# A change to a kernel

A Trainium2 kernel in Tile. Each change is traced through the code before it is run; then its result is given, and at the end why.

## The inputs

From the reference program:

~~~python
D_MODEL = 1024
BATCH = 1
SEQ = 128
DEPTH = 2
DEC_BATCH = 1
DEC_SEQ = 256
PAST_LEN = 128
GRID_W = 64
N_MIXERS = 2
N_S5_LAYERS = (DEPTH + 1) // 2
N_LRU_LAYERS = DEPTH // 2
S5_GROUP = 16
S5_GROUPS = D_MODEL // S5_GROUP
S5_STATE = 64
LRU_WIDTH = D_MODEL
LRU_BLOCKS = 16
LRU_BLOCK = LRU_WIDTH // LRU_BLOCKS
LRU_C = 8.0
CONV_W = 4
CONV_LEFT = 2
D_FF = 2816
ALPHA = (2.0 * DEPTH) ** 0.25
BETA = (8.0 * DEPTH) ** -0.25
LN_EPS = 1e-5
F32 = jnp.float32
kernel_name = "hybrid_s5_rglru_macaron_diffusion_step"
~~~

The reference program's inputs, by name, type and shape:

~~~text
x_prompt: float32 [1, 128, 1024]
x_sample: float32 [1, 256, 1024]
c: float32 [1, 1024]
state_s5: float32 [1, 1, 2, 2, 64, 64]
state_lru: float32 [1, 1, 2, 1024]
c_ctx: float32 [1024]
ada_w: float32 [2, 1024, 9216]
ada_b: float32 [2, 9216]
ln_g: float32 [2, 3, 1024]
ln_b: float32 [2, 3, 1024]
ffn_w_up: float32 [2, 2, 1024, 5632]
ffn_w_down: float32 [2, 2, 2816, 1024]
s5_w_in: float32 [1, 1024, 1024]
s5_a_re: float32 [1, 2, 64, 64]
s5_a_im: float32 [1, 2, 64, 64]
s5_log_dt: float32 [1, 2, 64]
s5_b_re: float32 [1, 64, 64, 16]
s5_b_im: float32 [1, 64, 64, 16]
s5_c_re: float32 [1, 64, 16, 64]
s5_c_im: float32 [1, 64, 16, 64]
s5_d: float32 [1, 1024]
s5_w_glu: float32 [1, 1024, 2048]
lru_w_in: float32 [1, 1024, 2048]
lru_conv_w: float32 [1, 4, 1024]
lru_conv_b: float32 [1, 1024]
lru_w_a: float32 [1, 2, 16, 64, 64]
lru_b_a: float32 [1, 2, 1024]
lru_w_x: float32 [1, 2, 16, 64, 64]
lru_b_x: float32 [1, 2, 1024]
lru_lambda: float32 [1, 2, 1024]
lru_w_out: float32 [1, 1024, 1024]
~~~

## The kernel

This version passes the check below. Parts that the changes do not touch are left out, as marked.

~~~python
from contextlib import ExitStack
import numpy as np
import concourse.bass as bass
from concourse import mybir
F32 = mybir.dt.float32
F32R = mybir.dt.float32r
I32 = mybir.dt.int32
ET = mybir.EngineType
AF = mybir.ActivationFunctionType
OP = mybir.AluOpType
PSUM = bass.MemoryType.PSUM
DRAM = bass.MemoryType.DRAM
D = 1024
NP, NS = 128, 256
N = NP + NS
KT = 8
FT = 22
ALPHA = 4.0 ** 0.25
EPS = 1e-5
Q = 8
NC_ = 49
ADA_BUFS = 3
ADA_VEC = [(0, 2, 2)] + [(1, s, kind) for s in range(3) for kind in range(3)]
NX = N + 4
CP = 64
LAG = 22
OSV = 1, 1, 1, 1, 0, 0, 0, 0
PRO = 3
AHEAD = 7
SK = 0
ADAS = 4, 2
STG = 5
COLS = ((0, NP, 0), (NP, N, 1))
def vw(t, off, dims, p0=0, np_=None):
    ps, n = t.ap[0]
    n = n if np_ is None else np_
    return bass.AP(t.tensor, t.offset + p0 * ps + off, [[ps, n]] + [list(d) for d in dims])
def backbone(ctx, tc, a, o):
    nc = tc.nc
    V, S, G, PE = nc.vector, nc.scalar, nc.gpsimd, nc.tensor
    def pool(name, bufs=1, **k):
        return ctx.enter_context(tc.tile_pool(name=name, bufs=bufs, **k))
    def phase(st, name, side="left"):
        return st.enter_context(tc.tile_pool(name=name, bufs=1, side=side, reuse_waits="tile"))
# ... lines 45 to 56 left out
    def psum():
        return mmp.tile([128, 512], F32, name="mm", tag="mm")
    def psaux():
        return aux.tile([128, 512], F32, name="aux", tag="aux")
    def wtile():
        return scr.tile([128, N], F32, name="w", tag="w", bufs=4)
    cond = const.tile([128, KT, 38], F32, name="cond")
    G.memset(cond, 0.0)
    cs = sml.tile([128, KT, 2], F32, name="cs", tag="gs")
    nc.sync.dma_start(cs, a["cond"])
    mod = {}
    for l in range(2):
        for s in range(3):
            mod[l, s] = const.tile([128, 3, KT, 2], F32, name=f"mod{l}{s}")
    def ada_chunks():
        for l in range(2):
            for s in range(3):
                groups = [[(0, tp), (1, tp)] for tp in range(4)] if (l, s) == (0, 0) else \
                    [[(kind, tp) for tp in range(4)] for kind in (0, 1)]
                for group in groups + [[(2, tp) for tp in range(4)]]:
                    if (l, s, group[0][0]) in ADA_VEC:
                        vec_todo.extend((l, s, group[0][0], t) for t in range(KT))
                        continue
                    for j in range(len(group)):
                        for kh in range(2):
                            yield l, s, group, j, kh
# ... lines 83 to 90 left out
    def ada_room(pool, bufs):
        assert not any(x[2] for x in ada_loaded)
        ada_extra[:] = pool, bufs, 0
    def ada_load(cap=99, q=nc.gpsimd):
        while ada_todo and len(ada_loaded) < min(cap, ADA_BUFS + ada_extra[1]):
            extra = ada_extra[2] < ada_extra[1]
            pool = ada_extra[0] if extra else adp
            w = pool.tile([128, 4, 256], F32, name="adaw", tag="adaw", bufs=ada_extra[1] if extra else ADA_BUFS)
            ada_extra[2] += extra
            c = ada_todo.pop(0)
            l, s, group, j, kh = c
            kind, tp = group[j]
            q.dma_start(w, a["ada_w"][l, s, kind * 4 + tp, kh])
            ada_loaded.append((c, w, extra))
    def ada_fill(n=1, load=True, bank=psaux, flush=True):
        for _ in range(n):
# ... lines 107 to 120 left out
            if kh == 1:
                if j == 0:
                    ada_acc[1] = evp.tile([128, 256], F32, name="adae", tag="adae")
# ... lines 124 to 128 left out
    def vec_pool():
        st = ExitStack()
        vec[3] = vp = phase(st, "vec")
        vec[:2] = vp.tile([128, 2, D], F32, name="cb"), adp.tile([128, 512], mybir.dt.bfloat16, name="dump", tag="adaw", bufs=ADA_BUFS)
        nc.sync.dma_start(vec[0], bass.AP(a["condr"].tensor, 0, [[0, 128], [1, 2 * D]]))
        S.activation(vec[0], vec[0], AF.Silu)
        return st
    def ada_vec():
# ... lines 137 to 141 left out
        if t == 0:
            vec[2] = vec[3].tile([128, KT, 2, 2], F32, name="part", tag="part")
# ... lines 144 to 149 left out
        if t == KT - 1:
# ... lines 151 to 153 left out
            ada_done.update((l, s, kind, tp) for tp in range(4))
    def ada_flush(bank=psaux):
        while ada_pend:
            l, s, group, ev = ada_pend.pop(0)
            ps = bank()
            n = len(group)
            for c in range(2):
                PE.matmul(ps[:, 8 * c:8 * c + 8], ev[:, 128 * c:128 * c + 128], sel, start=True, stop=True)
            t = lambda k, tp: k * 8 + tp * 2
            t0, dt = t(*group[0]), t(*group[1]) - t(*group[0])
            V.tensor_tensor(vw(mod[l, s], 2 * t0, [[2, 2], [2 * dt, n], [1, 2]]), vw(ps, 0, [[8, 2], [2, n], [1, 2]]),
                            vw(ada_b, (l * 3 + s) * 24 + t0, [[1, 2], [dt, n], [0, 2]]), op=OP.add)
            ada_done.update((l, s, *x) for x in group)
    def ada_need(l, s, kinds=(0, 1, 2), tps=range(4), flush=True):
        while True:
            need = [x for x in ((l, s, k, t) for k in kinds for t in tps) if x not in ada_done]
            if not need or not flush and ada_pend:
                return
            if need[0][:3] in ADA_VEC:
                ada_vec()
            elif any((l, s, *x) in need for p in ada_pend for x in p[2] if p[:2] == (l, s)) or not ada_loaded:
                ada_flush()
            else:
                ada_fill(load=ada_extra[0] is None)
                if ada_extra[0] is not None:
                    ada_load(len(ada_loaded) + len(ada_todo) - 48, q=nc.sync)
    def load_const(name):
        t = const.tile(list(a[name].shape), F32, name="c_" + name)
        nc.sync.dma_start(t, a[name])
        return t
# ... lines 184 to 190 left out
    r = act.tile([128, KT, N], F32, name="r")
    def load_x(*ks):
        for k in ks:
            nc.sync.dma_start(r[:, k, :], a["x"][k])
    load_x(0, 1)
    zero = const.tile([1, 32], F32R, name="zero")
    G.memset(zero.bitcast(F32), 0.0)
    omean = const.tile([128, 1], F32, name="omean")
    G.memset(omean, 1.0 / D)
    hh = act.tile([128, KT, 392], F32R, name="hh")
    hl = act.tile([128, KT, 392], F32R, name="hl")
    lag = const.tile([128, 6, KT], F32, name="lag")
    lab = const.tile([128, 6, KT], F32, name="lab")
    def fetched(src, n):
        raw = rawp.tile([128, 1024], F32, name="raw", tag="raw")
        nc.sync.dma_start(raw[:, :n], src)
        return raw
    def split_raw(raw, n, E=S):
        hi = hip.tile([128, 1024], F32R, name="hi", tag="hi")
        lo = lop.tile([128, 1024], F32R, name="lo", tag="lo")
        if E is S:
            S.activation(hi[:, :n], raw[:, :n], AF.Copy)
        else:
            E.tensor_copy(hi[:, :n], raw[:, :n])
        V.tensor_tensor(lo[:, :n], raw[:, :n], hi[:, :n], op=OP.subtract)
        return hi, lo
    def stream(src, n):
        return split_raw(fetched(src, n), n)
    def mm3(ps, w, c, xh, xl, start, stop):
        hi, lo = w
        PE.matmul(ps, hi[:, c:c + 128], xh, start=start, stop=False)
        PE.matmul(ps, hi[:, c:c + 128], xl, start=False, stop=False)
        PE.matmul(ps, lo[:, c:c + 128], xh, start=False, stop=stop)
    def load_pairs(srcs):
        return [[stream(src[:, kh * 1024:kh * 1024 + 1024], 1024) for src in srcs] for kh in range(2)]
    def pairs(w, n, xh, xl, at={}):
        ps = [(psum(), psum()) for _ in w[0]]
        for k in range(KT):
            if k in at:
                at[k]()
            for i, t in enumerate(w[k // 4]):
                if (k, i) in at:
                    at[k, i]()
                for ag in range(2):
                    mm3(ps[i][ag][:, :n], t, k % 4 * 256 + ag * 128, xh[:, k, :n], xl[:, k, :n], k == 0, k == KT - 1)
        return ps
    def load_singles(srcs):
        return [stream(src, 1024) for src in srcs]
    def singles(w, n, xh, xl, at={}):
        ps = [psum() for _ in w]
        for k in range(KT):
            if k in at:
                at[k]()
            for i, t in enumerate(w):
                mm3(ps[i][:, :n], t, k * 128, xh[:, k, :n], xl[:, k, :n], k == 0, k == KT - 1)
        return ps
    def params(i, t0=0, t1=KT, out=None):
        m = mod[divmod(i, 3)]
        if out is None:
            out = (sml.tile([128, KT, 2], F32, name="gs", tag="gs"), sml.tile([128, KT, 2], F32, name="bs", tag="bs"))
# ... lines 251 to 260 left out
    def split_act(src, k, n):
        S.activation(hh[:, k, :n], src, AF.Copy)
        V.tensor_tensor(hl[:, k, :n], src, hh[:, k, :n], op=OP.subtract)
    def modulate(k, gs, bs):
        h = wtile()
        for c0, c1, g in COLS:
            S.activation(h[:, c0:c1], r[:, k, c0:c1], AF.Identity, bias=bs[:, k, g:g + 1], scale=gs[:, k, g:g + 1])
        split_act(h, k, N)
    class Norm:
        def __init__(self, i):
            self.i = i
            self.sums = (scr.tile([128, N], F32, name="sum1", tag="sum1", bufs=1),
                         scr.tile([128, N], F32, name="sum2", tag="sum2", bufs=1))
            self.last = []
            self.st = ExitStack()
            if i < 5:
# ... lines 277 to 279 left out
                self.ph = pp.tile([128, KT, NX], F32R, name="ph")
                self.pl = pp.tile([128, KT, NX], F32R, name="pl")
# ... lines 282 to 285 left out
        def add(self, m):
# ... lines 287 to 290 left out
            else:
                sq = wtile()
                S.activation(sq, r[:, m, :], AF.Square)
                if self.i == 5 and m == KT - 1:
                    self.last = [(r[:, m, :], sq)]
                    return
                V.tensor_tensor(s1, s1, r[:, m, :], op=OP.add)
                V.tensor_tensor(s2, s2, sq, op=OP.add)
            if self.i < 5:
                w = wtile()
                for c0, c1, g in COLS:
                    S.activation(w[:, c0:c1], r[:, m, c0:c1], AF.Copy, scale=self.gs[:, m, g:g + 1])
                S.activation(self.ph[:, m, :N], w, AF.Copy)
                V.tensor_tensor(self.pl[:, m, :N], w, self.ph[:, m, :N], op=OP.subtract)
        def pre(self, load, group, srcs, n, then, early):
            srcs = [srcs[j:j + n] for j in range(0, len(srcs), n)]
            w, ps = [load(srcs[0])], []
            for j in range(len(srcs)):
                if j + 1 < len(srcs):
                    w.append(load(srcs[j + 1]))
                ps = ps + group(w[j], NX, self.ph, self.pl, {0: {4: self.stats}, 1: {4: self.spread}}.get(j, {}))
            nxt = load(then)
            early(ps)
            self.rest()
            return ps, nxt
        def stats(self):
            st = psaux()
            terms = [self.sums, *self.last]
            PE.matmul(st[:, 0:6], vw(zero, 0, [[0, 128]]), zero[:, 0:6], start=True, stop=False)
            for e, t in enumerate(terms):
                for j in range(2):
                    for c in range(3):
                        PE.matmul(st[:, j * 3 + c:j * 3 + c + 1], t[j][:, 128 * c:128 * c + 128], omean,
                                  start=False, stop=e == len(terms) - 1 and (j, c) == (1, 2))
            t = lambda n, w=3: sml.tile([128, w], F32, name=n, tag=n)
            mv, t3, nv, yn = t("mv", 6), t("t3"), t("nv"), t("yn", 6)
            y3, nm = yn[:, 0:3], yn[:, 3:6]
            E = V if self.i == 5 else G
# ... lines 329 to 334 left out
            for _ in range(3):
                E.tensor_tensor(t3, y3, y3, op=OP.mult)
                E.tensor_tensor(t3, t3, nv, op=OP.mult)
                if E is V:
                    V.scalar_tensor_tensor(y3, t3, 1.5, y3, op0=OP.add, op1=OP.mult)
                    continue
# ... lines 341 to 344 left out
            hi, lo = (sml.tile([128, 6], F32R, name=n, tag=n) for n in ("sthi", "stlo"))
# ... lines 346 to 348 left out
        def spread(self):
            self.rs = scr.tile([128, N], F32, name="rs", tag="rs", bufs=1)
            self.ms = scr.tile([128, N], F32, name="ms", tag="ms", bufs=1)
            for j, dst in enumerate((self.rs, self.ms)):
                ps = psaux()
                for c in range(3):
                    for e, v in enumerate(self.stat):
                        PE.matmul(ps[:, c * 128:c * 128 + 128], vw(v, 3 * j + c, [[0, 128]]), identr,
                                  start=e == 0, stop=e == 1)
                S.activation(dst, ps[:, :N], AF.Copy)
        def rest(self):
            i = self.i
            for k in range(KT):
                V.tensor_tensor(r[:, k, :], r[:, k, :], self.rs, op=OP.mult)
                V.tensor_tensor(r[:, k, :], r[:, k, :], self.ms, op=OP.add)
                modulate(k, self.gs, self.bs)
                G.tensor_scalar(r[:, k, :], r[:, k, :], lag[:, i, k:k + 1], lab[:, i, k:k + 1],
                                op0=OP.mult, op1=OP.add)
        def final(self):
            i = self.i
            on = {k: G if k in (2, 5) else V for k in range(KT)}
            scale = lambda k: on[k].tensor_tensor(r[:, k, :], r[:, k, :], self.rs, op=OP.mult)
            with tc.manual_schedule(engines={ET.DVE, ET.Activation, ET.Pool}):
                scale(0)
                scale(2)
                scale(1)
                for k in (0, 1, 3, 2, 4, 6, 5, 7):
                    if k > 2:
                        scale(k)
                    on[k].tensor_tensor(r[:, k, :], r[:, k, :], self.ms, op=OP.add)
                    S.activation(r[:, k, :], r[:, k, :], AF.Identity, bias=ln_b[:, i, k:k + 1],
                                 scale=ln_g[:, i, k:k + 1])
                    nc.sync.dma_start(o["y"][k], r[:, k, :])
        def apply(self, ps):
            gw = sml.tile([128, 4], F32, name="gw", tag="gw", bufs=4)
            V.tensor_copy(gw, ps[:, N:NX])
            t = wtile()
            V.tensor_tensor(t, ps[:, :N], self.rs, op=OP.mult)
            for c0, c1, g in COLS:
                V.scalar_tensor_tensor(t[:, c0:c1], self.ms[:, c0:c1], gw[:, g:g + 1], t[:, c0:c1],
                                       op0=OP.mult, op1=OP.add)
            return t, (gw[:, 2:3], gw[:, 3:4])
        def close(self):
            self.st.close()
    def ffn(i, splits, prev, side, before_last=None, first=None):
# ... lines 394 to 396 left out
        gate = sml.tile([128, KT, 2], F32, name="gate", tag="gate")
        nf0 = sum(splits[:1])
        zs = []
        def finish(z):
            zh = zp.tile([128, N], F32R, name="zh", tag="zh", bufs=max(splits))
            zl = zp.tile([128, N], F32R, name="zl", tag="zl", bufs=max(splits))
            S.activation(zh, z, AF.Copy)
            V.tensor_tensor(zl, z, zh, op=OP.subtract)
            zs.append((zh, zl))
        def evac(pa, pg):
            sl = scr.tile([128, N], F32, name="sl", tag="sl")
            z = wtile()
            S.activation(sl, pg[:, :N], AF.Silu)
            V.tensor_tensor(z, sl, pa[:, :N], op=OP.mult)
            finish(z)
        def evac_pre(pa, pg):
            sl = scr.tile([128, N], F32, name="sl", tag="sl")
            tg, bg = prev.apply(pg)
            ta, ba = prev.apply(pa)
            for c0, c1, g in COLS:
                S.activation(sl[:, c0:c1], tg[:, c0:c1], AF.Silu, bias=bg[g])
            for c0, c1, g in COLS:
                V.scalar_tensor_tensor(ta[:, c0:c1], ta[:, c0:c1], ba[g], sl[:, c0:c1], op0=OP.add, op1=OP.mult)
            finish(ta)
        with ExitStack() as st:
            f0 = 0
            up = lambda f: a["up"][l, s, f]
            for si, nf in enumerate(splits):
                zs.clear()
                f = f0
                if si == 0:
                    if prev is None:
                        f = 3
                        pss = first(lambda kh: [stream(up(j)[:, kh * 1024:kh * 1024 + 1024], 1024) for j in range(f)])
# ... lines 431 to 433 left out
                    else:
                        zp = phase(st, f"z{i}")
                        f = 3
                        pss, w = prev.pre(load_pairs, pairs, [up(j) for j in range(f)], 1, [up(f)],
                                          lambda pss: evac_pre(*pss[0]))
                        for ps in pss[1:]:
                            evac_pre(*ps)
                        prev.close()
                        evac(*pairs(w, N, hh, hl)[0])
                        f += 1
                while f < f0 + nf:
                    w = load_pairs([up(f)])
                    if not ada_loaded:
                        ada_load(q=nc.sync)
                    evac(*pairs(w, N, hh, hl, {k: side for k in (0, 2, 4, 6)[:SK if i and f + 1 == f0 + nf else 4]})[0])
                    f += 1
                if si == 0:
                    ada_need(l, s3)
                    G.tensor_scalar(gate, mod[l, s3][:, 2], 0.5, None, op0=OP.mult)
                if si == last:
                    if before_last is not None:
                        before_last()
                    norm = Norm(i)
                for m in range(KT):
                    ps = psum()
                    ws = [stream(a["down"][l, s, m, :, (f0 + k0) * 128:(f0 + min(k0 + 8, nf)) * 128],
                                 (min(k0 + 8, nf) - k0) * 128) for k0 in range(0, nf, 8)]
# ... lines 461 to 464 left out
                    for c0, c1, g in COLS:
                        V.scalar_tensor_tensor(r[:, m, c0:c1], ps[:, c0:c1], gate[:, m, g:g + 1], r[:, m, c0:c1],
                                               op0=OP.mult, op1=OP.add)
                    if si == last:
                        norm.add(m)
                f0 += nf
        return norm
    etd = dram.tile([16, 128, 1024], F32, name="etd")
    gd = dram.tile([16, 128, 1024], F32, name="gd")
    kd = dram.tile([2048, 240], F32, name="kd")
    td = dram.tile([128, 64, 128], F32, name="td")
    ud = dram.tile([KT, Q, 16, 8, NC_], F32, name="ud")
    yd = dram.tile([KT, Q, 16, 8, NC_], F32, name="yd")
    a8 = const.tile([128, 2, 2, 64], F32, name="a8")
    PI2 = (1.5703125, 4.837512969970703125e-4, 7.54978995489188e-8)
    MAGIC = 12582912.0
    def vexp(out, x, k, p):
        V.tensor_scalar(x, x, -87.0, 88.0, op0=OP.max, op1=OP.min)
        V.tensor_scalar(k, x, 1.4426950408889634, MAGIC, op0=OP.mult, op1=OP.add)
        V.tensor_scalar(k, k, MAGIC, None, op0=OP.subtract)
# ... lines 485 to 490 left out
        V.tensor_tensor(p, p, x, op=OP.mult)
        V.tensor_tensor(p, p, x, op=OP.mult)
        V.tensor_tensor(p, p, x, op=OP.add)
        V.tensor_scalar(p, p, 1.0, None, op0=OP.add)
        V.tensor_scalar(k, k, MAGIC + 127.0, None, op0=OP.add)
        V.tensor_scalar(k.bitcast(I32), k.bitcast(I32), 23, None, op0=OP.logical_shift_left)
        V.tensor_tensor(out, p, k, op=OP.mult)
    def s5_tables(gp_):
        par = gp_.tile([128, 192], F32, name="s5par")
        nc.sync.dma_start(par, a["s5a"])
        dsk = gp_.tile([128, 16], F32, name="s5dsk")
        nc.sync.dma_start(dsk, a["s5d"])
        mask = gp_.tile([128, 16], F32, name="s5mask")
        nc.sync.dma_start(mask, a["s5mask"])
        are, aim, ldt = par[:, 0:64], par[:, 64:128], par[:, 128:192]
        dt, mag, ang, kq, rr, z, sn, cs, t0, t1 = [gp_.tile([128, 64], F32, name=f"s5t{j}") for j in range(10)]
        vexp(dt, ldt, t0, t1)
        V.tensor_tensor(z, dt, are, op=OP.mult)
        vexp(mag, z, t0, t1)
        V.tensor_tensor(ang, dt, aim, op=OP.mult)
        yield
        V.tensor_scalar(t0, ang, 2.0 / np.pi, MAGIC, op0=OP.mult, op1=OP.add)
        V.tensor_scalar(kq, t0, MAGIC, None, op0=OP.subtract)
# ... lines 514 to 516 left out
        V.tensor_tensor(z, rr, rr, op=OP.mult)
        V.tensor_scalar(t0, z, -1.9515295891e-4, 8.3321608736e-3, op0=OP.mult, op1=OP.add)
        V.tensor_tensor(t0, t0, z, op=OP.mult)
        V.scalar_tensor_tensor(t0, t0, -1.6666654611e-1, z, op0=OP.add, op1=OP.mult)
        V.tensor_tensor(t0, t0, rr, op=OP.mult)
        V.tensor_tensor(sn, t0, rr, op=OP.add)
        V.tensor_scalar(t0, z, 2.443315711809948e-5, -1.388731625493765e-3, op0=OP.mult, op1=OP.add)
        V.tensor_tensor(t0, t0, z, op=OP.mult)
        V.scalar_tensor_tensor(t0, t0, 4.166664568298827e-2, z, op0=OP.add, op1=OP.mult)
        V.tensor_tensor(t0, t0, z, op=OP.mult)
        V.scalar_tensor_tensor(t0, z, -0.5, t0, op0=OP.mult, op1=OP.add)
        V.tensor_scalar(cs, t0, 1.0, None, op0=OP.add)
        V.tensor_scalar(t0, kq, 0.25, -0.375, op0=OP.mult, op1=OP.add)
        V.tensor_scalar(t0, t0, MAGIC, None, op0=OP.add)
        V.tensor_scalar(t0, t0, MAGIC, None, op0=OP.subtract)
        V.scalar_tensor_tensor(kq, t0, -4.0, kq, op0=OP.mult, op1=OP.add)
        V.tensor_scalar(t0, kq, 2.0, None, op0=OP.is_equal)
        V.tensor_scalar(t1, kq, 0.0, None, op0=OP.is_equal)
        V.tensor_tensor(t1, t1, t0, op=OP.subtract)
        V.tensor_scalar(t0, kq, 3.0, None, op0=OP.is_equal)
        V.tensor_scalar(ang, kq, 1.0, None, op0=OP.is_equal)
        V.tensor_tensor(ang, ang, t0, op=OP.subtract)
        V.tensor_tensor(rr, sn, t1, op=OP.mult)
        V.tensor_tensor(z, cs, ang, op=OP.mult)
        V.tensor_tensor(rr, rr, z, op=OP.add)
        V.tensor_tensor(z, cs, t1, op=OP.mult)
        V.tensor_tensor(t0, sn, ang, op=OP.mult)
        V.tensor_tensor(z, z, t0, op=OP.subtract)
        pw = gp_.tile([128, 2, 9, 64], F32, name="s5pw", tag="gch", bufs=2)
# ... lines 546 to 550 left out
        tp = gp_.tile([128, 2, 640], F32, name="s5tp")
        tq = gp_.tile([128, 640], F32, name="s5tq")
        def cmul(outr, outi, ar, ai, br, bi, dims):
            p = [vw(tp, j * 640, dims) for j in range(2)]
            V.tensor_tensor(p[0], ar, br, op=OP.mult)
            V.tensor_tensor(p[1], ai, bi, op=OP.mult)
            V.tensor_tensor(outr, p[0], p[1], op=OP.subtract)
            V.tensor_tensor(p[0], ar, bi, op=OP.mult)
            V.tensor_tensor(p[1], ai, br, op=OP.mult)
            V.tensor_tensor(outi, p[0], p[1], op=OP.add)
        for h in (1, 2, 4):
            P = lambda ri, e: vw(pw, ri * 576 + e * 64, [[64, h], [1, 64]])
            B = lambda ri: vw(pw, ri * 576 + h * 64, [[0, h], [1, 64]])
            cmul(P(0, h + 1), P(1, h + 1), P(0, 1), P(1, 1), B(0), B(1), [[64, h], [1, 64]])
        V.tensor_tensor(t0, are, are, op=OP.mult)
        V.tensor_tensor(t1, aim, aim, op=OP.mult)
        V.tensor_tensor(t0, t0, t1, op=OP.add)
# ... lines 568 to 570 left out
        V.tensor_tensor(t0, mag, are, op=OP.mult)
        V.tensor_tensor(t1, ang, aim, op=OP.mult)
        V.tensor_tensor(t0, t0, t1, op=OP.add)
        V.tensor_tensor(sn, t0, dt, op=OP.mult)
        V.tensor_tensor(t0, ang, are, op=OP.mult)
        V.tensor_tensor(t1, mag, aim, op=OP.mult)
        V.tensor_tensor(t0, t0, t1, op=OP.subtract)
        V.tensor_tensor(cs, t0, dt, op=OP.mult)
# ... lines 579 to 582 left out
        pe = gp_.tile([128, 2, 8, 64], F32, name="s5pe")
        pg = gp_.tile([128, 2, 10, 64], F32, name="s5pg")
# ... lines 585 to 592 left out
        def build_e(ch):
            g0 = ch * 4
            bc = gp_.tile([128, 4, 64], F32, name="s5bc", tag="bc", bufs=2)
            nc.sync.dma_start(bc, a["s5bc"][ch])
            ncr = gp_.tile([128, 64], F32, name="s5ncr", tag="ncr")
            V.tensor_scalar(ncr, bc[:, 2, :], -1.0, None, op0=OP.mult)
            bb = gp_.tile([128, 2, 80], F32, name="s5bb", tag="bb", bufs=2)
# ... lines 600 to 604 left out
            E = gp_.tile([128, 4, 2, 128], F32, name="s5E", tag="ech")
# ... lines 606 to 610 left out
        def build_g(ch, bc, ncr):
            g0 = ch * 4
            Gt = gp_.tile([128, 4, 2, 160], F32, name="s5G", tag="gch", bufs=2)
# ... lines 614 to 626 left out
        def store_e(ch, E):
            eo = gp_.tile([128, 1024], F32, name="s5eo", tag="eo")
            for j in range(2):
                pt = psum()
                for b in range(4):
                    PE.transpose(pt[:, b * 128:b * 128 + 128], E[:, j * 2 + b // 2, b % 2, :], ident)
                S.activation(eo[:, j * 512:j * 512 + 512], pt, AF.Copy)
                yield
            nc.gpsimd.dma_start(etd[ch], eo)
        def taps(ch, bb, Gt):
            kx = (psum(), psum())
            for ri in range(2):
                for d in range(2):
                    for q in range(4):
                        PE.matmul(kx[d][32 * q:32 * q + 32, 0:128], bb[64 * d:64 * d + 64, ri, q * 16:q * 16 + 32],
                                  Gt[64 * d:64 * d + 64, q, ri, 32 * d:32 * d + 128],
                                  start=ri == 0, stop=ri == 1, tile_position=(64 * d, 32 * q))
            ks = gp_.tile([128, 240], F32, name="s5ks", tag="ks")
            S.activation(ks[:, 0:128], kx[1][:, 0:128], AF.Copy)
            S.activation(ks[:, 128:240], kx[0][:, 16:128], AF.Copy)
            V.tensor_tensor(ks[:, 112:128], ks[:, 112:128], kx[0][:, 0:16], op=OP.add)
            V.scalar_tensor_tensor(ks[:, 112:128], mask, dsk[:, ch:ch + 1], ks[:, 112:128], op0=OP.mult, op1=OP.add)
            nc.gpsimd.dma_start(kd[ch * 128:ch * 128 + 128], ks)
# ... lines 650 to 671 left out
        def side():
            c[0] += 1
            if gen[0] is None and c[0] > slots:
                return
            if c[1] < n and (c[0] * n >= (c[1] + 1) * slots or c[1] < soon and c[0] % 2 == 0):
                c[1] += 1
                (ada_vec if c[1] <= nvec else ada_fill)()
            elif gen[0] is not None:
                with tc.high_priority(offset=-120):
                    next(gen[0], None)
# ... lines 682 to 684 left out
    def s5(i, prev):
        l, s3 = divmod(i, 3)
        with ExitStack() as st:
            sa = phase(st, "s5a")
            Ut = sa.tile([128, 64 * NC_ + 16], F32, name="s5U")
            G.memset(Ut[:, 64 * NC_:], 0.0)
            U = Ut[:, :64 * NC_].rearrange("p (g c) -> p g c", c=NC_)
            ucols = lambda g, w=CP: Ut[:, g * NC_:g * NC_ + w]
            def stage():
                return sa.tile([128, Q, NC_], F32, name="s5stg", tag="stg", bufs=STG)
# ... lines 695 to 697 left out
            def proj(ms, ps, pre):
                for m, p in zip(ms, ps):
# ... lines 700 to 708 left out
                    if pre:
                        S.activation(stg[:, :, 17:49], ins, AF.Identity, bias=b[1])
                    else:
                        S.activation(stg[:, :, 17:49], ins, AF.Copy)
                    nc.scalar.dma_start(by_channel(ud, m), stg)
            def place(ms):
                for m in ms:
                    nc.gpsimd.dma_start(U[:, m * 8:m * 8 + 8, :].rearrange("p g c -> p (g c)"), by_place(ud, m))
            ps, nxt = prev.pre(load_singles, singles, [sin(j) for j in range(6)], 2, [sin(6), sin(7)],
                               lambda ps: proj(range(3), ps, True))
            proj((3,), ps[3:4], True)
            prev.close()
            with ExitStack() as st2:
                sp = phase(st2, "s5b")
                init = sp.tile([128, 128], F32, name="s5init")
                nc.gpsimd.dma_start(init, a["s5s0"])
                sb = sp.tile([128, 50, 2, 64], F32, name="s5sb")
                G.memset(sb[:, 0], 0.0)
                def on_act(o, i):
                    S.activation(o, i, AF.Copy)
                def inputs(b):
                    if b < 4:
                        et = early[b]
                    else:
                        et = rawp.tile([128, 1024], F32, name="raw", tag="raw")
                        nc.sync.dma_start(et, etd[b])
                    px = psum()
                    for g in range(4):
                        for ri in range(2):
# ... lines 738 to 747 left out
                def steps(E, g0, n):
                    for k in range(32):
                        f0, ns = (k, 2) if k < 16 else (17 + k, 1)
                        av = lambda j: vw(a8, j * 128 + g0, [[0, ns], [64, 2], [1, n]])
                        sv = lambda o, d: vw(sb, f0 * 128 + g0 + o, [[17 * 128, ns], [d, 2], [1, n]])
                        new = wtile if E is V else (lambda: sp.tile([128, 4 * n], F32, name="s5p", tag="p", bufs=2))
                        p1, p2 = (vw(new(), 0, [[2 * n, ns], [n, 2], [1, n]]) for _ in range(2))
                        yield E.tensor_tensor(p1, av(0), sv(0, 64), op=OP.mult)
                        yield E.tensor_tensor(p2, av(1), sv(64, -64), op=OP.mult)
                        yield E.tensor_tensor(sv(128, 64), sv(128, 64), p1, op=OP.add)
                        yield E.tensor_tensor(sv(128, 64), sv(128, 64), p2, op=OP.add)
                al = {}
                def al_tiles():
                    for m in range(8):
                        p_, tag = ((hip, "hi"), (lop, "lo"))[m % 2]
                        al[m] = p_.tile([128, 1024], F32R, name="al", tag=tag).bitcast(F32)
                def align(copy, m, c0, n, s0, dr, d):
                    copy(vw(al[m], c0, [[1, n], [8 * NC_, 2], [NC_, 8]], 64 * d, 64),
                         vw(sb, s0 * 128 + m * 8, [[128 * dr, n], [64, 2], [1, 8]], 64 * d, 64))
                def twice(py, g, n):
                    return vw(py, g * NC_, [[512 - CP - g * NC_, 2], [1, n]])
                def direct(m):
                    py = psum() if m < 6 else psaux()
                    tt = rawp.tile([128, 1024], F32, name="raw", tag="raw")
                    nc.sync.dma_start(tt.rearrange("p (g c) -> p g c", c=128), td[:, m * 8:m * 8 + 8, :])
                    PE.matmul(py, vw(zero, 0, [[0, 128]]), vw(zero, 0, [[0, 512]]), start=True, stop=False)
                    for g in range(8):
                        PE.matmul(twice(py, g, NC_), tt[:, g * 128:g * 128 + 128],
                                  vw(Ut, (m * 8 + g) * NC_, [[0, 2], [1, NC_]]), start=False, stop=False)
                    return py
                def outputs(m, py, gt):
                    for g in range(8):
                        for ri in range(2):
                            c0 = ((g % 4) * 2 + ri) * 128
                            PE.matmul(twice(py, g, NC_), gt[g // 4][:, c0:c0 + 128],
                                      vw(al[m], (ri * 8 + g) * NC_, [[0, 2], [1, NC_]]), start=False,
                                      stop=g == 7 and ri == 1)
                    Y = sp.tile([128, 8, NC_], F32, name="s5Y", tag="Y", bufs=3)
                    S.activation(Y, vw(py, 0, [[NC_, 8], [1, NC_]]), AF.Gelu_apprx_tanh)
                    nc.scalar.dma_start(by_place(yd, m), Y.rearrange("p g c -> p (g c)"))
                def fetch(m):
                    yc = stage()
                    nc.sync.dma_start(yc, by_channel(yd, m))
                    return yc.rearrange("p t c -> p (t c)")
                with tc.manual_schedule(engines={ET.Pool}):
# ... lines 793 to 797 left out
                    with tc.manual_schedule(engines={ET.DVE, ET.Activation, ET.SP}):
                        py, yc = {}, {}
                        def first_part(m):
                            align(on_act, m, 0, 34, 0, 1, 0)
                            align(on_act, m, 0, 16, 15, -1, 1)
                        def second_part(m):
                            copy = on_act if m < 3 else V.tensor_copy
                            align(copy, m, 34, 15, 34, 1, 0)
                            align(copy, m, 16, 33, 49, -1, 1)
                        def split(m, e):
                            if e == 0:
                                S.activation(hh[:, m, :392], yc[m], AF.Copy)
                            else:
                                V.tensor_tensor(hl[:, m, :392], yc[m], hh[:, m, :392], op=OP.subtract)
# ... lines 812 to 814 left out
                            for _, g0, n in blocks:
                                if b * 4 + 4 == g0 + n:
                                    part = lambda t, o: vw(t, o + g0, [[64, 2], [1, n]])
                                    on_act(part(sb, 17 * 128), part(init, 0))
                        for m in range(8):
                            py[m] = direct(m)
                        ada_room(early[4], 4)
                        ada_load(6, nc.sync)
                        first, second, third = (steps(*x) for x in blocks)
                        for j in range(128 + 4 * LAG):
                            if j < 128:
                                next(first)
                            if j >= 4 * LAG:
# ... lines 828 to 835 left out
                        for part, m in ((f, 0), (f, 1), (f, 2), (s_, 0), (s_, 1), (y, 0), (s_, 2), (f, 3), (f, 4), (y, 1),
                                        (s_, 3), (y, 2), (f, 5), (s_, 4), (y, 3), (f, 6), (f, 7), (s_, 5), (y, 4),
                                        (s_, 6), (y, 5), (s_, 7), (y, 6), (y, 7)):
                            part(m)
                            if part is y:
                                ws += [fetched(x, 1024) for x in ahead[:2]]
                                ahead = ahead[2:]
                                for k in (m,) if m < 0 else (m - 1,) if m < 7 else (6, 7):
                                    if k >= 0 and k not in yc:
                                        yc[k] = fetch(k)
                                if m > 2:
                                    split(m - 3, 0)
                                    split(m - 3, 1)
                                for j in {5: (0,), 6: (1, 2)}.get(m, ()):
                                    glu_w.append(split_raw(ws[16 + j], 1024))
                                if m in (2, 3):
                                    ada_fill(ADAS[m - 2], False, psum, False)
                        nc.gpsimd.dma_start(o["s5"], sb[:, 16])
                        for j, m in ((3, 5), (4, 6), (5, 7)):
# ... lines 855 to 861 left out
        with ExitStack() as st:
            sg_ = phase(st, "s5g")
            norm = None
            def evac(m, pa, pg):
                sg = sg_.tile([128, 392], F32, name="sg", tag="sg", bufs=2)
                S.activation(sg, pg[:, :392], AF.Sigmoid)
                V.tensor_tensor(sg, sg, pa[:, :392], op=OP.mult)
                for c0, cn, k0, g in ((0, 16, 0, 0), (128, 32, 17, 1)):
                    rv = vw(r, m * N + c0, [[Q, cn], [1, Q]])
                    V.scalar_tensor_tensor(rv, vw(sg, k0, [[1, cn], [NC_, Q]]), gate[:, m, g:g + 1], rv,
                                           op0=OP.mult, op1=OP.add)
            side = beside(8 + 4 * 2, 0)
            for m0, n, ks in ((0, 3, range(8)), (3, 1, (0, 2, 4, 6)), (4, 1, (0, 2, 4, 6)), (5, 1, ()), (6, 1, ()), (7, 1, ())):
                if m0 == 0:
                    w = [glu_w[:3], glu_w[3:]]
                else:
                    w = load_pairs([a["s5glu"][m0 + j] for j in range(n)])
                pss = pairs(w, 392, hh, hl, {k: side for k in ks})
                if m0 == 0:
                    ada_need(l, s3)
                if m0 == 4:
                    norm = Norm(i)
                for j, ps in enumerate(pss):
                    evac(m0 + j, *ps)
                for m in {4: (0, 1, 2), 5: (3, 4), 6: (5, 6), 7: (7,)}.get(m0, ()):
                    norm.add(m)
        return norm
    lrp = {}
    lst = ExitStack()
    def lru_params():
        lp = phase(lst, "lrup", side="right")
        par = lp.tile([128, 4, 2, KT], F32, name="lpar")
        nc.sync.dma_start(par, a["lrupar"])
        cw = lp.tile([128, 5, KT], F32, name="lcw")
        nc.sync.dma_start(cw, a["lruconv"])
        lam = par[:, 0]
        t = [lp.tile([128, 2, KT], F32, name=f"lt{j}") for j in range(4)]
        s4, n8 = lp.tile([128, 2, KT], F32, name="ls4"), lp.tile([128, 2, KT], F32, name="ln8")
        V.tensor_scalar(t[0], lam, -1.0, None, op0=OP.mult)
        V.tensor_tensor(t[1], lam, t[0], op=OP.min)
        vexp(t[1], t[1], t[2], t[3])
        V.tensor_scalar(t[2], t[1], 2.0, None, op0=OP.add)
        V.reciprocal(t[2], t[2])
        V.tensor_tensor(t[1], t[1], t[2], op=OP.mult)
        V.tensor_tensor(t[2], t[1], t[1], op=OP.mult)
# ... lines 907 to 910 left out
        V.tensor_tensor(t[3], t[3], t[1], op=OP.mult)
        V.tensor_scalar(t[0], t[0], 0.0, None, op0=OP.max)
        V.scalar_tensor_tensor(t[0], t[3], 2.0, t[0], op0=OP.mult, op1=OP.add)
        V.tensor_scalar(s4, t[0], 4.0, None, op0=OP.mult)
        V.tensor_scalar(n8, t[0], -8.0, None, op0=OP.mult)
        lrp.update(par=par, cw=cw, s4=s4, n8=n8)
    def lru(i, prev):
# ... lines 918 to 922 left out
        xc = la.tile([128, KT, N], F32, name="lxc")
        gt = la.tile([128, KT, N], F32, name="lgt")
        fin = la.tile([128, 2, KT], F32, name="lfin")
        lin = lambda m: a["lruin"][m // 2, :, (m % 2) * 1024:(m % 2) * 1024 + 1024]
        lout = lambda m: a["lruout"][m // 2, :, (m % 2) * 1024:(m % 2) * 1024 + 1024]
        def conv(m, t, b=None):
            if b is not None:
                for c0, c1, g in COLS:
                    S.activation(t[:, c0:c1], t[:, c0:c1], AF.Identity, bias=b[g])
            S.activation(xc[:, m], t[:, :N], AF.Identity, bias=cw[:, 4, m:m + 1], scale=cw[:, 2, m:m + 1])
        def taps(m, t):
            x = xc[:, m]
            for k in (0, 1, 3):
                for c0, c1, _ in COLS:
                    lo, hi = c0 + max(0, 2 - k), c1 - max(0, k - 2)
                    V.scalar_tensor_tensor(x[:, lo:hi], t[:, lo + k - 2:hi + k - 2], cw[:, k, m:m + 1], x[:, lo:hi],
                                           op0=OP.mult, op1=OP.add)
        R, GI, W, LW = {}, {}, {}, {}
        def gate_weights(m):
            LW[m] = rawp.tile([128, 2, 2, 2, 128], F32, name="raw", tag="raw")
            nc.sync.dma_start(LW[m], a["lruw"][m])
        def gates(mm):
            for d in range(2):
                R[mm, d] = lb.tile([128, N], F32, name="lR", tag="lR", bufs=11)
                GI[mm, d] = lb.tile([128, N], F32, name="lG", tag="lG", bufs=11)
                for ax, (dst, bias) in enumerate(((R[mm, d], ba), (GI[mm, d], bx))):
                    ps = psum()
                    PE.matmul(ps[:, :N], LW[mm // 2][:, mm % 2, d, ax, :], xc[:, mm], start=True, stop=True)
                    S.activation(dst, ps[:, :N], AF.Sigmoid, bias=bias[:, d, mm:mm + 1])
            for d in range(2):
                G.tensor_tensor(GI[mm, d], GI[mm, d], xc[:, mm], op=OP.mult)
        def decay(mm):
            for d in range(2):
                W[mm, d] = lb.tile([128, N], F32, name="lW", tag="lW", bufs=5) if d else xc[:, mm]
                A = R[mm, d]
                S.activation(W[mm, d], A, AF.Tanh, scale=s4[:, d, mm:mm + 1])
            for d in range(2):
                A = R[mm, d]
                S.activation(A, A, AF.Exp, scale=n8[:, d, mm:mm + 1])
        def root(mm):
            for d in range(2):
                S.activation(W[mm, d], W[mm, d], AF.Sqrt)
        def scan(mm):
            w, A, B = ([x[mm, d] for d in range(2)] for x in (W, R, GI))
            for d in range(2):
                V.scalar_tensor_tensor(w[d], A[d], 1.0, w[d], op0=OP.add, op1=OP.mult)
            for d in range(2):
                V.tensor_tensor(B[d], B[d], w[d], op=OP.mult)
            for c0, c1, g in COLS:
                for d in range(2):
                    h = h0[:, d, mm:mm + 1] if g else 0.0
                    q = (lambda x: x[:, c0:c1]) if d == 0 else (lambda x: vw(x, c1 - 1, [[-1, c1 - c0]]))
                    V.tensor_tensor_scan(q(w[d]), q(A[d]), q(B[d]), h, op0=OP.mult, op1=OP.add)
            for d in range(2):
                e = NP - 1 if d == 0 else 0
                G.tensor_copy(fin[:, d, mm:mm + 1], w[d][:, e:e + 1])
            V.tensor_tensor(w[0], w[0], w[1], op=OP.add)
            V.tensor_tensor(gt[:, mm, :], gt[:, mm, :], w[0], op=OP.mult)
        def out_split(mm):
            if OSV[mm]:
                V.tensor_copy(hh[:, mm, :N], gt[:, mm, :])
                V.tensor_tensor(hl[:, mm, :N], gt[:, mm, :], hh[:, mm, :N], op=OP.subtract)
            else:
                split_act(gt[:, mm, :], mm, N)
        def gelu(m0, ps):
            for j, p in enumerate(ps):
                S.activation(gt[:, m0 - 8 + j, :], p[:, :N], AF.Gelu_apprx_tanh)
        def two(raws, E=G):
            return [split_raw(x, 1024, E) for x in raws]
        ps, w = prev.pre(load_singles, singles, [lin(j) for j in range(4)], 2, [lin(j) for j in range(4, 8)],
                          lambda ps: None)
        raw = lambda m: fetched(lin(m) if m < 16 else lout(m - 16), 1024)
        prod = lambda w: singles(w, N, hh, hl)
        with tc.manual_schedule(engines={ET.DVE, ET.Activation}):
            ps45 = prod(w[:2])
            gate_weights(0)
            gate_weights(1)
            r8 = [raw(8), raw(9)]
            x = {j: prev.apply(ps[j]) for j in range(2)}
            conv(0, *x[0])
            conv(1, *x[1])
            taps(0, x[0][0])
            x[2] = prev.apply(ps[2])
            taps(1, x[1][0])
            conv(2, *x[2])
            ps67 = prod(w[2:])
            w8 = two(r8)
            r10 = [raw(10)]
            x[3] = prev.apply(ps[3])
            conv(3, *x[3])
            taps(2, x[2][0])
            taps(3, x[3][0])
            prev.close()
            lb = phase(st, "lrub")
            r10.append(raw(11))
            for j in range(2):
                conv(4 + j, ps45[j])
            for j in range(2):
                taps(4 + j, ps45[j])
            gelu(8, prod(w8))
            for j in range(2):
                conv(6 + j, ps67[j])
            w10 = two(r10)
            gates(0)
            gates(1)
            for j in range(2):
                taps(6 + j, ps67[j])
            gate_weights(2)
            r12 = [raw(12), raw(13)]
            p10 = prod(w10)
            w12 = two(r12)
            decay(0)
            decay(1)
            root(0)
            root(1)
            for mm in (2, 3, 4):
                gates(mm)
            scan(0)
            scan(1)
            r14 = [raw(14), raw(15)]
            r16 = [raw(16)]
            gate_weights(3)
            p12 = prod(w12)
            w14 = two(r14)
            p14 = prod(w14)
            w16 = two(r16, V)
            for mm in (2, 3, 4):
                decay(mm)
            for mm in (2, 3, 4):
                root(mm)
            gelu(10, p10)
            gelu(12, p12)
            out_split(0)
            out_split(1)
            gates(5)
            gates(6)
            scan(2)
            gates(7)
            r16 = [raw(j) for j in range(17, 20)]
            scan(3)
            w16 += two(r16[:2], V)
            out_split(2)
            scan(4)
            for mm in (5, 6, 7):
                decay(mm)
            for mm in (5, 6, 7):
                root(mm)
            gelu(14, p14)
            out_split(3)
            w16 += two(r16[2:])
            out_split(4)
            for mm in (5, 6, 7):
                scan(mm)
                out_split(mm)
        nc.sync.dma_start(o["lru"], fin)
        st.close()
        lst.close()
        gate = mod[l, s3][:, 2]
        ada_need(l, s3)
        norm = None
        ws = [w16, load_singles([lout(4)])]
        for m0, n in ((0, 4), (4, 1), (5, 1), (6, 1), (7, 1)):
            psm = singles(ws.pop(0), N, hh, hl)
            if m0 + n < 7:
                ws.append(load_singles([lout(m0 + n + 1)]))
            if norm is None:
                norm = Norm(i)
            for j, ps in enumerate(psm):
# ... lines 1091 to 1097 left out
    def gen_done():
        for _ in gen[0]:
            pass
        gen[0] = None
        gst.close()
        ep = phase(est, "s5e", side="right")
        for b in range(4):
            early.append(ep.tile([128, 1024], F32, name="s5e", tag="adaw", bufs=4))
            nc.sync.dma_start(early[b], etd[b])
        early.append(ep)
    out = [None]
    def enter(tp, part=None):
        if part != 1:
            for k in (2 * tp, 2 * tp + 1):
                v = r[:, k, NP:N].rearrange("p (a b) -> p a b", b=64)
                pos = vw(posr, k * 4, [[1, 4], [0, 64]]) if k < 4 else vw(posc[0], (k - 4) * 64, [[0, 4], [1, 64]])
                V.tensor_tensor(v, v, pos, op=OP.add)
            ada_need(0, 0, (0, 1), (tp,), part is None)
        if part == 0:
            return
# ... lines 1118 to 1122 left out
    def first(load):
# ... lines 1124 to 1134 left out
        ps = pairs(w, N, hh, hl, at)
        eye = scr.tile([128, N], F32, name="eye", tag="rs", bufs=1)[:, :128]
# ... lines 1137 to 1143 left out
    identr = const.tile([128, 128], F32R, name="ident")
    ident = identr.bitcast(F32)
    ln_g = const.tile([128, 6, KT], F32, name="c_ln_g")
    ln_b = const.tile([128, 6, KT], F32, name="c_ln_b")
    with tc.manual_schedule(engines={ET.PE}):
        gen[0] = s5_tables(phase(gst, "s5gen", side="right"))
        norm = ffn(0, (8, 7, 7), None, beside(125, 42, 9), gen_done, first)
        V.tensor_scalar(lag, ln_g, ALPHA, None, op0=OP.mult)
        V.tensor_scalar(lab, ln_b, ALPHA, None, op0=OP.mult)
        norm = s5(1, norm)
        with vec_pool():
# ... lines 1155 to 1162 left out
def _layout(inp):
    f = lambda k: np.asarray(inp[k])
    A = {}
# ... lines 1166 to 1188 left out
    A["down"] = f("ffn_w_down").reshape(2, 2, FT, 128, KT, 128).transpose(0, 1, 4, 3, 2, 5).reshape(2, 2, KT, 128, FT * 128)
    two = lambda w, n: w.reshape(KT, 128, n, 2, 128).transpose(2, 1, 3, 0, 4).reshape(n, 128, 2048)
    A["s5in"] = two(f("s5_w_in")[0].reshape(D, KT, 8, 16).swapaxes(2, 3), 4)
    A["s5glu"] = f("s5_w_glu")[0].reshape(KT, 8, 16, 2 * D).swapaxes(1, 2).reshape(KT, 128, 2, KT, 128).transpose(3, 1, 0, 2, 4).reshape(KT, 128, 2048)
# ... lines 1193 to 1219 left out
_OUTS = {"y": (KT, 128, N), "s5": (128, 2, 64), "lru": (128, 2, KT)}
def kernel(**inputs):
# ... lines 1222 to 1226 left out
    a = {k[3:]: nc.dram_tensor(k, v.shape, F32, kind="ExternalInput").ap() for k, v in arrays.items()}
    o = {k: nc.dram_tensor("out_" + k, s, F32, kind="ExternalOutput").ap() for k, s in _OUTS.items()}
# ... lines 1229 to 1239 left out
~~~

## The check

Each version is built for the chip and then run in the instruction-level simulator with its race detector on. The run must end, and the outputs must be finite and agree with the reference within bounds. A version can fail by a data race, a semaphore race, a deadlock, NaN or inf, wrong values, a read of memory that it has not written, or a refusal by the build. The simulator fills memory that was never written with NaN and refuses most reads of bytes that still belong to an earlier tile. Tile gives a tile its slot at its first write; tiles of one tag take their slots in the order in which the code first writes them, while other ready work may be reordered; a deadlock over slots is found when the kernel is built.

## Change 1, to the kernel above

~~~diff
--- before.py
+++ after.py
@@ -357,13 +357,14 @@
                                   start=e == 0, stop=e == 1)
                 S.activation(dst, ps[:, :N], AF.Copy)
         def rest(self):
-            i = self.i
             for k in range(KT):
                 V.tensor_tensor(r[:, k, :], r[:, k, :], self.rs, op=OP.mult)
                 V.tensor_tensor(r[:, k, :], r[:, k, :], self.ms, op=OP.add)
                 modulate(k, self.gs, self.bs)
-                G.tensor_scalar(r[:, k, :], r[:, k, :], lag[:, i, k:k + 1], lab[:, i, k:k + 1],
-                                op0=OP.mult, op1=OP.add)
+        def carry(self, ks):
+            for k in ks:
+                S.activation(r[:, k, :], r[:, k, :], AF.Identity, bias=lab[:, self.i, k:k + 1],
+                             scale=lag[:, self.i, k:k + 1])
         def final(self):
             i = self.i
             on = {k: G if k in (2, 5) else V for k in range(KT)}
@@ -446,6 +447,8 @@
                     if not ada_loaded:
                         ada_load(q=nc.sync)
                     evac(*pairs(w, N, hh, hl, {k: side for k in (0, 2, 4, 6)[:SK if i and f + 1 == f0 + nf else 4]})[0])
+                    if prev is not None and si == 0:
+                        prev.carry((f - 4,) if f < 10 else (6, 7))
                     f += 1
                 if si == 0:
                     ada_need(l, s3)
@@ -818,6 +821,7 @@
                                     on_act(part(sb, 17 * 128), part(init, 0))
                         for m in range(8):
                             py[m] = direct(m)
+                        prev.carry(range(KT))
                         ada_room(early[4], 4)
                         ada_load(6, nc.sync)
                         first, second, third = (steps(*x) for x in blocks)
@@ -941,12 +945,12 @@
         def gate_weights(m):
             LW[m] = rawp.tile([128, 2, 2, 2, 128], F32, name="raw", tag="raw")
             nc.sync.dma_start(LW[m], a["lruw"][m])
-        def gates(mm):
+        def gates(mm, bank=psum):
             for d in range(2):
                 R[mm, d] = lb.tile([128, N], F32, name="lR", tag="lR", bufs=11)
                 GI[mm, d] = lb.tile([128, N], F32, name="lG", tag="lG", bufs=11)
                 for ax, (dst, bias) in enumerate(((R[mm, d], ba), (GI[mm, d], bx))):
-                    ps = psum()
+                    ps = bank()
                     PE.matmul(ps[:, :N], LW[mm // 2][:, mm % 2, d, ax, :], xc[:, mm], start=True, stop=True)
                     S.activation(dst, ps[:, :N], AF.Sigmoid, bias=bias[:, d, mm:mm + 1])
             for d in range(2):
@@ -1010,33 +1014,34 @@
             r10 = [raw(10)]
             x[3] = prev.apply(ps[3])
             conv(3, *x[3])
-            taps(2, x[2][0])
-            taps(3, x[3][0])
             prev.close()
             lb = phase(st, "lrub")
             r10.append(raw(11))
             for j in range(2):
                 conv(4 + j, ps45[j])
+            gates(0, psaux)
+            gates(1, psaux)
+            for j in range(2, 4):
+                taps(j, x[j][0])
             for j in range(2):
                 taps(4 + j, ps45[j])
-            gelu(8, prod(w8))
+            p8 = prod(w8)
             for j in range(2):
                 conv(6 + j, ps67[j])
             w10 = two(r10)
-            gates(0)
-            gates(1)
+            decay(0)
+            decay(1)
+            root(0)
+            root(1)
             for j in range(2):
                 taps(6 + j, ps67[j])
             gate_weights(2)
             r12 = [raw(12), raw(13)]
             p10 = prod(w10)
+            gelu(8, p8)
             w12 = two(r12)
-            decay(0)
-            decay(1)
-            root(0)
-            root(1)
             for mm in (2, 3, 4):
-                gates(mm)
+                gates(mm, psaux)
             scan(0)
             scan(1)
             r14 = [raw(14), raw(15)]
@@ -1044,36 +1049,38 @@
             gate_weights(3)
             p12 = prod(w12)
             w14 = two(r14)
-            p14 = prod(w14)
-            w16 = two(r16, V)
             for mm in (2, 3, 4):
                 decay(mm)
             for mm in (2, 3, 4):
                 root(mm)
+            w16 = two(r16, V)
             gelu(10, p10)
             gelu(12, p12)
-            out_split(0)
-            out_split(1)
-            gates(5)
-            gates(6)
             scan(2)
-            gates(7)
             r16 = [raw(j) for j in range(17, 20)]
+            gates(5, psaux)
+            gates(6, psaux)
             scan(3)
-            w16 += two(r16[:2], V)
-            out_split(2)
+            gates(7, psaux)
+            p14 = prod(w14)
             scan(4)
+            w16 += two(r16[:2])
             for mm in (5, 6, 7):
                 decay(mm)
             for mm in (5, 6, 7):
                 root(mm)
-            gelu(14, p14)
+            out_split(0)
+            out_split(1)
+            out_split(2)
             out_split(3)
             w16 += two(r16[2:])
+            gelu(14, p14)
+            prev.carry(range(4))
             out_split(4)
             for mm in (5, 6, 7):
                 scan(mm)
                 out_split(mm)
+                prev.carry({5: (4, 5), 6: (6, 7)}.get(mm, ()))
         nc.sync.dma_start(o["lru"], fin)
         st.close()
         lst.close()
~~~

### Trace

1. The hunks, in order.
 - `rest`/`carry`: `rest` loses the Pool `G.tensor_scalar` on `r[:, k, :]`. A new `carry(ks)` does the same multiply-add on ScalarE, using `lag`/`lab`.
 - - `ffn`: in the while loop of the first split, with `prev` set, after each `evac(*pairs(...))`, `prev.carry((f - 4,) if f < 10 else (6, 7))`.
 - `s5`: `prev.carry(range(KT))` after the eight `direct(m)`.
 - `gates`: takes `bank=psum`, so its PSUM tag may become "aux".
 - `lru`, first part: `taps(2)`/`taps(3)` move later (tag "w"); `gates(0)`, `gates(1)`, `decay`, `root` move earlier; `gelu(8, ...)` moves later; `p8` is named.
 - `lru`, second part: `p14`, the `w16` splits, `out_split(0..3)` and `gates(5..7)` are reordered. One split goes from V to the default G, and `prev.carry` is added for k 0-3, 4-5 and 6-7. Tags touched: "mm", "aux", "raw", "hi", "lo", "lR", "lG", "lW".

2. Operands of `carry`. It issues `S.activation(r[:, k, :], r[:, k, :], AF.Identity, bias=lab[...], scale=lag[...])`. Bias and scale are [128,1] SBUF columns. The Trainium skill (ScalarE: Activation LUTs) says ACTIVATE computes func(scale*in + bias) with per-partition pointers, so this is lag*r + lab, as the Pool instruction gave. `lag` and `lab` are filled from `ln_g` and `ln_b` right after `ffn(0, ...)`, before `s5(1, norm)`, the first consumer. `self.i` is the previous norm's index, the same `i` that `rest` used. Legal and written.

3. Does anything read `r` between `rest` and `carry` expecting the scaled value? In `rest`, `modulate(k, ...)` reads unscaled `r`, as before. In `s5`, the next printed use is `evac`'s `rv`, after the manual block. In `lru`, the code after `ada_need(l, s3)` is partly left out, but it lies after all carries. In `ffn`, the next use is the down-projection's `V.scalar_tensor_tensor(r[:, m, c0:c1], ...)`, after the while loop of split 0. `carry` overwrites `r` after `modulate`'s reads; Tile orders that from the access history.

4. Is each k carried exactly once?
 - `s5`: `range(KT)`, once.
 - `lru`: `range(4)`, then mm=5 gives (4,5), mm=6 gives (6,7), mm=7 gives (). All eight, once.
 - `ffn` with `prev`: `f = 3`, one extra evac, `f += 1`, so the while loop starts at 4. Trips 4, 5, ..., 9 carry 0..5 and trip 10 carries 6 and 7. That is complete exactly when `splits[0]` is 11. With 8 it would leave out 4-7, and with 12 it would carry 6 and 7 twice. The calls with `prev` set lie in the partly left-out body after `with vec_pool():`. FT = 22 is 11+11 and the constant 10 fits that, but no printed line shows it. This remains the one open dependency.

5. PSUM sizes. In `s5`, `py[m]` uses `psum()` for m<6 and `psaux()` for 6 and 7, all eight open together. There are 8 banks of 2 KiB, so "mm" has 6 slots and "aux" 2.

6. "mm" slots in `lru`. ps0-3 plus ps45 fill 6. ps67 needs two back: `apply(ps[0])` and `apply(ps[1])` precede it and feed nothing circular. `p8` takes the slots of ps2 and ps3, whose `apply` precede it on DVE. `p10` takes those of ps45 after `taps(4)`, `taps(5)`, earlier on DVE. At `p12`, ps67 has been freed by `taps(6)`, `taps(7)`, and p8 by `gelu(8, p8)`. At `p14`, `gelu(10)` and `gelu(12)` precede on ScalarE. No wait points backwards.

7. "aux" in `gates`. Each call makes four matmuls into two slots, each emptied by its Sigmoid. Could PE's fixed order block? For gates(0), ScalarE's earlier work is conv(0..5). conv(3) needs `apply(ps[3])` and conv(4), conv(5) need ps45, both earlier on PE and DVE. For gates(2..4), `gelu(8, p8)` comes first on ScalarE; p8 precedes on PE. The accumulator kept by `ada_fill` is partly left out, but no `ada_fill` stands inside `lru`'s block, and one free slot would still suffice.

8. Delayed `taps(2)`, `taps(3)`. x[0..3] hold four "w" tiles of four slots. Between the `apply` calls and the taps, no `wtile()` is called: conv writes `xc`, and conv(4), conv(5) use PSUM. `prev.close()` frees the norm's pool, while "w" lives in `scr`. `x[j][0]` is the tile of the tuple `(t, bias)`. Closed by `bufs=4`.

9. Is `xc` complete before each gate? `taps(0)`, `taps(1)` run before `gates(0, psaux)`. taps(2..5) precede gates(2..4), and taps(6), taps(7) precede gates(5..7). `decay(0)` writes `xc[:, 0]` as W after the gate matmuls and the Pool product have read it; these are tracked reads.

10. "lR"/"lG", 11 slots. Gates 0-4 take 10. gates(5) needs two and scan(0..2) precede it. gates(7) makes 16 in total and needs five released; scan(0..3) give eight. "lW", 5 slots: decay(5..7) needs three, released by scan(0..2) and their `fin` copies. Fine.

11. `gt` and `hh`. gelu(8) precedes scan(0), gelu(10) precedes scan(2), gelu(12) scan(4), and gelu(14) scan(6). `out_split(0)` overwrites `hh[:, 0]`, which every `prod` reads; p14, the last, now precedes it in the code. Had p14 followed, values would be wrong; it does not.

12. "hi"/"lo". The four-source `singles(ws.pop(0), ...)` reads four pairs for its first k, so there are at least 4 slots. Before p14: w14 (2) and w16[0] (1) make 3. With w12 still live it is 5, but p12 is earlier on PE and waits on none of these. Then w16 grows to 3 after p14 and 4 at the end. Moving two copies to Pool touches only SBUF, so Pool is legal there.

13. "raw". The allocation order is unchanged: LW0, LW1, r8..r11, LW2, r12..r16, LW3, r17..r19. At w16[0], LW2, r14, r15 and r16 suffice, and gates(5) needs only LW2. At r17, LW2 and LW3 are held, and their gates precede w16's consumption of r17 without needing it. No cycle.

14. In `s5`, the eight carries sit in ScalarE's manual order ahead of the scan's interleaving. They wait on `rest`'s work and on the earlier writes of `lag` and `lab`, all traced before them, so no cycle forms there.

15. Weighing: ordering, slots, coverage in `s5` and `lru`, and operands all close. The riskiest access is the `ffn` carry, closed by `(f - 4,) if f < 10 else (6, 7)` for an 11-wide first split, which is not printed. Next is the reordered p14 against `out_split`, closed by its place ahead of `out_split(0)`. The forecast is a pass, with wrong values as the remaining risk.

Verdict before the run: it passes the check (chance of passing: 86 in 100).

### Result

The version passed the check. It also gave the right result on a Trainium2 chip.

## Why change 1 passed

A near version read memory that it had not written, or went out of bounds:

~~~text
RuntimeError: Attempt to read data for sbuf tensor lgt_12201 (id: 1772) accessed memory that's potentially conflicting with
  - zh_11301 (line 402, 
~~~

From that version to this one:

~~~diff
--- before.py
+++ after.py
@@ -1055,7 +1055,7 @@
                 root(mm)
             w16 = two(r16, V)
-            scan(2)
             gelu(10, p10)
             gelu(12, p12)
+            scan(2)
             r16 = [raw(j) for j in range(17, 20)]
             gates(5, psaux)
~~~

The easiest break was the reordered stretch of `lru` where GELU tiles are written and then multiplied. `gelu(10, p10)` writes `gt[:, m0 - 8 + j, :]`, that is `gt` slices 2 and 3. `scan(2)` ends with `V.tensor_tensor(gt[:, mm, :], gt[:, mm, :], w[0], op=OP.mult)`, which reads slice 2. This version keeps `gelu(10, p10)` ahead of `scan(2)`, so the read follows its writer. Likewise `gelu(8, p8)` stands ahead of `scan(0)`, `gelu(12, p12)` ahead of `scan(4)`, and `gelu(14, p14)` ahead of `scan(6)`.

The near version differs only in placing `scan(2)` before `gelu(10, p10)`. Slice 2 then has no writer before its read, and the later `gelu` becomes a write after that read. The message fits: the read of `lgt_12201` meets bytes still credited to `zh_11301`, an earlier FFN tile. The reading instruction is cut off in the message, but the multiply is the only read of `gt` in `scan(2)`, and `scan(2)` is the only call that the differing lines move.

The rule comes from the check's text: the simulator refuses most reads of bytes that still belong to an earlier tile. The message shows it applied. What the near version would give on a chip is not run.

The trace in hindsight. Step 11 decided it: "gelu(10) precedes scan(2)" is exactly the order that the near version breaks. Step 4 rested on an unprinted width of 11 for the first split; the correct result supports full coverage of the carry there, though the call itself stays unprinted. Steps 5, 12 and 13 leaned on unprinted buffer counts for "mm", "aux", "hi", "lo" and "raw"; the build found no deadlock over them. The counts in step 10 hold: 16 tiles over 11 slots need five releases, and four scans give eight.

To carry over. When calls are reordered in a hand-ordered schedule, map each call's index to the slice it writes (here `m0 - 8 + j`) and check that this writer still stands in the code before the first read of that slice.
